# A change to a kernel

A Trainium2 kernel in raw Bass. Each change is traced through the code before it is run; then its result is given, and at the end why.

## The inputs

From the reference program:

~~~python
D_MODEL = 1024
BATCH = 1
SEQ = 512
DEPTH = 1
RET_HEADS = 4
RET_DK = 256
RET_DV = 512
RET_CHUNK = 128
RET_QK_W = RET_HEADS * RET_DK
RET_V_W = RET_HEADS * RET_DV
ATT_GROUPS = ((128, 1), (512, 4), (2048, 16))
N_ATT_GROUPS = len(ATT_GROUPS)
ATT_HEADS_PER_GROUP = 4
ATT_HEAD_DIM = 128
ATT_GROUP_W = ATT_HEADS_PER_GROUP * ATT_HEAD_DIM
N_ATT_HEADS = N_ATT_GROUPS * ATT_HEADS_PER_GROUP
REL_BUCKETS = 32
REL_MAX_DIST = 2048
D_FF = 4 * D_MODEL
N_BRANCHES = 2
RMS_EPS = 1e-6
GN_EPS = 1e-5
ROPE_BASE = 10000.0
IN_SIZES = ([RET_QK_W, RET_QK_W, RET_V_W, RET_V_W]
            + [ATT_GROUP_W] * (3 * N_ATT_GROUPS)
            + [D_MODEL] * N_BRANCHES)
IN_COLS = sum(IN_SIZES)
IN_OFFSETS = [sum(IN_SIZES[:i + 1]) for i in range(len(IN_SIZES) - 1)]
DEPTH_2 = 2
GRID_W = 64
CTX_LEN = 256
N_GROUPS = 4
GROUP_W = D_MODEL // N_GROUPS
HEAD_DIM = 64
N_HEADS = GROUP_W // HEAD_DIM
NA_WIN_ROWS = 8
NA_WIN_COLS = 16
SGU_CHUNK = 128
DIFF_QK_DIM = HEAD_DIM // 2
def setup_inputs(seed=0):
    out = dict(first_inputs(seed))
    for name, value in second_inputs(seed + 1).items():
        if name != "x":
            out[name + "_2"] = value
    return out
def setup_inputs(seed=0):
    import zlib
    import numpy as np
    out = dict(_drawn_inputs(seed))
    spreads = {}
    factors = {'norm1_g': 5.035,
     'ret_gn_g': 8.0,
     'ret_gn_b': 8.0,
     'norm2_g': 3.656,
     'norm1_g_2': 8.0,
     'norm2_g_2': 4.787,
     'na_rpb_2': 38.24,
     'sgu_ln_g_2': 8.0,
     'sgu_ln_b_2': 8.0,
     'sgu_b_2': 8.0,
     'diff_lq1_2': 8.0,
     'diff_lk1_2': 8.0,
     'diff_lq2_2': 8.0,
     'diff_lk2_2': 8.0,
     'diff_subln_g_2': 64.0,
     'final_g_2': 9.058}
    for name, (base, spread) in spreads.items():
        noise = np.random.default_rng([zlib.crc32(name.encode()), seed]).standard_normal(out[name].shape)
        drawn = base * np.exp(spread * noise) if base else spread * noise
        out[name] = __import__('jax').numpy.asarray(drawn.astype(out[name].dtype))
    for name, factor in factors.items():
        out[name] = (out[name] * factor).astype(out[name].dtype)
    return out
~~~

## The kernel

This version passes the check below. Parts that the changes do not touch are left out, as marked.

~~~python
from contextlib import ExitStack
import concourse.bass as bass
from concourse import mybir
F32 = mybir.dt.float32
F32R = mybir.dt.float32r
ALU = mybir.AluOpType
ACT = mybir.ActivationFunctionType
AX = mybir.AxisListType
P = 128
DM = 1024
KT = DM // P
S = 512
# ... lines 13 to 21 left out
NEG = -1e30
# ... lines 23 to 25 left out
GW = 256
HD = 64
NA_ROWS, NA_COLS, GRID = 8, 16, 64
NB_DR, NB_W = 2 * NA_ROWS - 1, 128
NB_ROW = NB_DR * NB_W
DIFF_D = 32
# ... lines 32 to 49 left out
def bc(ap, n):
    return bass.AP(ap.tensor, ap.offset, [ap.ap[0], [0, n], *ap.ap[1:]])
# ... lines 52 to 85 left out
class Item:
    def __init__(self, head, tile, of_ctx, group, pos, size):
        self.head, self.tile, self.ctx, self.group, self.pos, self.size = head, tile, of_ctx, group, pos, size
        self.keys = SC if of_ctx else S + SC
def att_items(l):
    its = [Item(h, t, False, h, t, 4) for h in range(4) for t in range(4)]
# ... lines 92 to 94 left out
def build(nc, d, out):
# ... lines 96 to 103 left out
    ctx = ExitStack()
    with ctx:
        def at(name, shape, dtype, offset):
            return nc.alloc_sbuf_tensor_at(name, shape, dtype, offset=offset)
        def sem(name):
            return ctx.enter_context(nc.semaphore(name))
# ... lines 110 to 118 left out
        ident = at("ident", [P, P], F32, o)
# ... lines 120 to 170 left out
        rpb = [at(f"rpb{i}", [GRID, NB_DR, NB_W], F32, F1 + 8192 * i) for i in range(2)]
# ... lines 172 to 217 left out
        y_sq = at("y_sq", [P, 4, HD], F32, Q2 + 36864)
# ... lines 219 to 230 left out
        subln = at("subln", [P, HD], F32, Q2 + 40608)
        na_mask = at("na_mask", [P, GRID], F32, Q2 + 40864)
# ... lines 233 to 244 left out
        na_bias = at("na_bias", [P, 4, NB_DR - 1, GRID], F32, H0 + 28672)
        qz_hi = [at(f"qz_hi{i}", [P, 2, S], F32R, H0 + 4096 * i) for i in range(2)]
        qz_lo = [at(f"qz_lo{i}", [P, 2, S], F32R, H0 + 8192 + 4096 * i) for i in range(2)]
# ... lines 248 to 260 left out
        PS = ctx.enter_context(nc.psum_tensor("psum", [P, 8, 512], F32))
# ... lines 262 to 301 left out
        acc_free = sem("acc_free")
        merged_a = sem("merged_a")
        sc_done, mx_done, exp_done, p_ready, t_done, pt_ready, apv_done, att_hi_done, att_lo_done = (
            sem(s) for s in ("att_scores", "att_max", "att_exp", "att_p", "att_pt_psum", "att_pt",
                             "att_pv", "att_hi", "att_lo"))
        mf_done, mhi_done, mlo_done = sem("merge_f32"), sem("merge_hi"), sem("merge_lo")
        relu_done, midhi_done, midlo_done = sem("relu_done"), sem("mid_hi_done"), sem("mid_lo_done")
        yt_done, yt_evac, out_done = sem("out_transposed"), sem("out_evac"), sem("out_done")
        v3_t, v2_t, v3_done = sem("vec3_transposed"), sem("vec2_transposed"), sem("vec3_done")
        vrow2_in, lam_in, lam_dot, lam_exp = (sem(n_) for n_ in ("vrow2_in", "lam_in", "lam_dot", "lam_exp"))
        rpb_in, nb_out = [sem("rpb_in0"), sem("rpb_in1")], [sem("nb_out0"), sem("nb_out1")]
        ctx_in, ct_done, ct_read = sem("ctx_in"), sem("ct_done"), sem("ct_read")
        cc_in, rope2_in, ws_in, dft_in, ln_in, bb_in = (
            sem(n_) for n_ in ("cc_in", "rope2_in", "ws_in", "dft_in", "ln_in", "bb_in"))
        f1_done, u_evac, rot_done, rot_read, ws_done, wst_ready, f2_done, f2_read = (
            sem(n_) for n_ in ("f1_done", "u_evac", "rot_done", "rot_read", "ws_done", "wst_ready", "f2_done", "f2_read"))
        mv_ready, lnstd_ready, vn_ready, sg_done, sg_out = (
            sem(n_) for n_ in ("ln_stats", "ln_std_ready", "v_normed", "sgu_mm", "sgu_out"))
        (df_s, df_split, df_mx, df_e1, df_e2, df_comb, df_t, df_pt, df_pv, df_out, ss_ready, ystd_ready, yd_ready, df_hi,
         nqz_ready, nqzhi_done, nk_hi, nk_split) = (
            sem(n_) for n_ in ("df_s1", "df_split", "df_max", "df_e1", "df_e2", "df_comb", "df_t", "df_pt", "df_pv", "df_out",
                               "df_squares", "df_std", "df_normed", "df_hi", "nqz_ready",
# ... lines 324 to 329 stand in the diff
        wada2 = d["ada_w_2"].rearrange("l (k p) n -> l p k n", p=P)
        win2 = d["w_in_2"].rearrange("l (k p) n -> l p k n", p=P)
        wout2 = d["w_out_2"].rearrange("l (k p) n -> l p k n", p=P)
        wf12 = d["w_ff1_2"].rearrange("l (k p) n -> l p k n", p=P)
        wf22 = d["w_ff2_2"].rearrange("l (k p) n -> l p k n", p=P)
        av_dram = nc.dram_tensor("av_scratch", [2, S, 256], F32, kind="Internal").ap()
        u_dram = nc.dram_tensor("u_scratch", [ATT_HEADS, P, UCOLS], F32, kind="Internal").ap()
        win = d["w_in"].rearrange("l (k p) n -> p (l k) n", p=P)
        wro = d["w_ret_out"].rearrange("l (k p) n -> p (l k) n", p=P)
        wao = d["w_att_out"].rearrange("l (k p) n -> p (l k) n", p=P)
        wo = d["w_o"].rearrange("l (k p) n -> p (l k) n", p=P)
        wf1 = d["w_ff1"].rearrange("l (k p) n -> p (l k) n", p=P)
        wf2 = d["w_ff2"].rearrange("l (k p) n -> p (l k) n", p=P)
        wada = d["w_ada"].rearrange("l (k p) n -> p (l k) n", p=P)
        block = ctx.enter_context(nc.Block())
        def feed(sp, load, w1, w2, n0, between=None):
            def first(b, n, p0):
                for j in range(2):
                    load(n + j, (p0 + j) % 2, w1[:, :, bass.ds(512 * b + 256 * j, 256)])
            def second(b, n, p0):
                for j in range(4):
                    load(n + j, (p0 + j) % 2, w2[:, bass.ds(4 * b, 4), 256 * j:256 * j + 256], 4)
# ... lines 352 to 363 left out
        def _(sp):
# ... lines 365 to 368 left out
            def cols(w, c, k0=0, kt=KT):
                return w[:, k0:k0 + kt, bass.ds(c, 256)]
            sp.dma_start(x_tok[:], d["x"].rearrange("b (t p) n -> p (b t) n", p=P)).then_inc(x_in, 16)
            sp.dma_start(ident[:], d["ident"]).then_inc(const_in, 16)
            for name, (r0, rows) in V1.items():
                sp.dma_start(vrow1[r0:r0 + rows], d[name].rearrange("a (r p) -> (a r) p", p=P)).then_inc(vrow_in, 16)
            for name, (r0, rows) in V3.items():
                src = d[name].rearrange("l g p -> (l g) p") if name == "sgu_b_2" else d[name].rearrange("a (r p) -> (a r) p", p=P)
                sp.dma_start(vrow3[r0:r0 + rows], src).then_inc(vrow3_in, 16)
# ... lines 378 to 381 left out
            for j, name in enumerate(("diff_lq1_2", "diff_lk1_2", "diff_lq2_2", "diff_lk2_2")):
                sp.dma_start(lrow[:, j], bass.AP(d[name].tensor, 0, [[0, P], [DIFF_D, 2], [1, DIFF_D]])).then_inc(lam_in, 16)
            for l in range(2):
                for name, (r0, rows) in V2.items():
                    src = d[name].rearrange("l (r p) -> l r p", p=P)[l]
                    sp.dma_start(vrow2[V2_LAYER * l + r0:V2_LAYER * l + r0 + rows], src).then_inc(vrow2_in, 16)
# ... lines 388 to 390 left out
            def ret_head(h, n, with_out, first=False):
# ... lines 392 to 394 left out
                if with_out:
                    for j in range(4):
                        load(n + 2 + j, j % 2, wro[:, bass.ds(4 * h - 4, 4), 256 * j:256 * j + 256], 4)
# ... lines 398 to 406 left out
            with sp.Fori(1, RET_HEADS) as h:
                sp.wait_ge(s_masked, 4 * h)
                sp.dma_start(decay[:], d["decay"][bass.ds(h, 1)].rearrange("a p s -> (a p) s")).then_inc(decay_in, 16)
# ... lines 410 to 438 left out
            for l in range(2):
                n = FU[f"w_in_{l}"]
                for j in range(9):
                    load(n + j, (n + j) % 2, cols(win2[l], 256 * COLUMN[j]))
                    if j == 4:
# ... lines 444 to 447 left out
                        for half, name in enumerate(("sgu_ln_g_2", "sgu_ln_b_2")):
                            sp.dma_start(ln_gb[:, half], bass.AP(d[name].tensor, l * GW, [[0, P], [1, GW]])).then_inc(ln_in, 16)
                        sp.dma_start(subln[:], bass.AP(d["diff_subln_g_2"].tensor, l * HD, [[0, P], [1, HD]])).then_inc(ln_in, 16)
                        sp.dma_start(na_mask[:], d["na_mask"]).then_inc(ln_in, 16)
                def stack(dst, c0, w, src, quads, a, half, landed):
                    r0, t0 = 64 * a + 32 * half, 2 * a + half
                    for q in quads:
                        sp.dma_start(dst[32 * q:32 * q + 32, t0:8:4, c0:c0 + w].bitcast(F32),
                                     src[r0:r0 + 32].bitcast(F32)).then_inc(landed, 16)
# ... lines 457 to 482 left out
                for h in range(4):
                    for up in range(2):
                        src = bass.AP(nb_dram.tensor, (l * 4 + h) * GRID * NB_ROW + (1 - up) * NB_W + GRID - 1,
                                      [[NB_ROW - 1, GRID], [NB_W, NB_DR - 1], [1, GRID]])
                        sp.dma_start(na_bias[up * GRID:(up + 1) * GRID, h], src).then_inc(bb_in, 16)
# ... lines 488 to 491 left out
            for i in range(8):
                sp.wait_ge(yt_evac, i + 1)
                c_ = slice(512 * (i // 4), 512 * (i // 4) + 512)
                sp.dma_start(out.rearrange("b (t p) n -> p (b t) n", p=P)[:, i % 4, c_],
                             x_out[:, i % 4, c_]).then_inc(out_done, 16)
            sp.wait_ge(out_done, 128)
        @block.tensor
        def _(pe):
# ... lines 500 to 571 left out
            pe.transpose(X0[:, 0:V1_ROWS], vrow1[:], ident[0:V1_ROWS, 0:V1_ROWS]).then_inc(vec_t, 1)
            pe.wait_ge(x_in, 16)
            for k in range(KT):
                if k >= 2:
                    pe.wait_ge(xt_read, k - 1)
                for t in range(4):
                    mm = pe.transpose(G[k % 2][:, t * P:(t + 1) * P], x_tok[:, t, k * P:(k + 1) * P], ident[:])
                mm.then_inc(xt_done, 1)
            pe.wait_ge(vrow3_in, 16 * len(V3))
            pe.transpose(X1[:, 0:V3_ROWS], vrow3[:], ident[0:V3_ROWS, 0:V3_ROWS]).then_inc(v3_t, 1)
# ... lines 582 to 595 left out
            def twin_sums(ks):
                s = norm_count[0]
                for k in ks:
                    pe.wait_ge(sq_ready, 8 * s + k + 1)
                    for t in range(4):
                        c_ = 16 * t + 2 * k
                        mm = pe.matmul(X1[:, c_:c_ + 2], n_sq[k % 2][:, t * P:(t + 1) * P], g_sq[:, k, :], start=True, stop=True)
# ... lines 603 to 651 left out
            def ret_head(h, n, with_out, first=False):
# ... lines 653 to 656 left out
                if first:
                    pe.wait_ge(vrow2_in, 16 * 2 * len(V2))
                    pe.transpose(C1[:, P:2 * P], vrow2[:], ident[:]).then_inc(v2_t, 1)
# ... lines 660 to 695 left out
            def bias_table(head):
# ... lines 697 to 702 left out
                def rel_b(i):
                    return bass.AP(rel, i, [rel[:].ap[0], [0, P]])
# ... lines 705 to 728 left out
            def att_transposes(i):
# ... lines 730 to 732 left out
                for t in range(6):
                    dst = X0[:, t * P:(t + 1) * P] if t < 4 else X1[:, (t - 4) * P:(t - 3) * P]
                    mm = pe.transpose(dst, sb[i % 2][:, t * P:(t + 1) * P], ident[:])
# ... lines 736 to 820 left out
            def context_tiles():
                pe.wait_ge(ctx_in, 16)
                for k in range(KT):
                    if k >= 2:
                        pe.wait_ge(ct_read, k - 1)
                    for t in range(2):
                        mm = pe.transpose((X0, C0)[k % 2][:, t * P:(t + 1) * P], c_tok[:, t, k * P:(k + 1) * P], ident[:])
                    mm.then_inc(ct_done, 1)
            feed_forward(FU["ff"], 0, 2, 0, (hs_ready, lambda k: 8 + k + 1), None, "", ahead=context_tiles, twin=True)
            def attention(l, kind, sems, score, values, free, last_copied):
# ... lines 831 to 834 left out
                for i in range(len(its) + 1):
                    if i + 2 < len(its):
                        score(i + 2, its[i + 2])
                    if i:
# ... lines 839 to 841 left out
                        if it.pos == 0 and nt <= 4:
                            free(it)
                        for t in range(nt):
                            mm = pe.matmul(O2[:, it.pos * HD:(it.pos + 1) * HD], pt2[:, t, :],
                                           values[:, t + 6 - nt, it.head * HD:(it.head + 1) * HD], start=t == 0, stop=t == nt - 1)
                        mm.then_inc(pv, 1)
                    if i < len(its):
# ... lines 849 to 852 left out
                        for t in range(it.keys // P):
                            if t == 4 and it.pos == 0:
                                free(it)
                            mm = pe.transpose(T2[:, t * P:(t + 1) * P], sba[i % 2][:, t * P:(t + 1) * P], ident[:])
                        mm.then_inc(done_t, 1)
            for l in range(2):
# ... lines 859 to 911 left out
                for g in range(4):
                    mm = pe.transpose(G[0][:, g * P:(g + 1) * P], ws[:, g, :], ident[:])
# ... lines 914 to 916 left out
                for t in range(T):
                    for g in range(4):
                        c_ = (t % 2) * GW + g * HD
                        mm = pe.matmul(G[1 + t // 2][:, c_:c_ + HD], wst[:, g, :], sgu[:, t, GW + g * HD:GW + (g + 1) * HD],
# ... lines 921 to 941 left out
                def df_score(i, it):
                    tok = slice(it.tile * P, (it.tile + 1) * P)
                    if it.pos == 0:
                        if it.ctx:
# ... lines 946 to 950 left out
                    for half in range(2):
                        t_ = 2 * it.head + half
                        q_ = (qcs if it.ctx else qs)[:, t_, tok]
                        for a_, b_ in ([(S, S + SC)] if it.ctx else [(0, SC), (SC, S + SC)] if half else [(0, S), (S, S + SC)]):
                            c_ = 768 * half + a_ - (S if it.ctx else 0)
                            mm = pe.matmul(S3[i % 2][:, c_:c_ + b_ - a_], q_, ks[:, t_, a_:b_], start=True, stop=True)
# ... lines 957 to 960 left out
                    if l:
                        pe.wait_ge(na_out, g0)
                    if g0 + it.group:
                        pe.wait_ge(df_out, g0 + it.group)
                def na_free(it):
                    pe.wait_ge(df_out, g0 + groups)
                    if g0 + it.group:
                        pe.wait_ge(na_out, g0 + it.group)
                attention(l, "diff", (df_t, df_pt, df_comb, df_pv, df_out), df_score, dfv, df_free, lambda: None)
                def na_score(i, it):
                    c = it.head // 2
                    tok = slice(it.tile * P, (it.tile + 1) * P)
                    dst = S3[i % 2]
                    if it.pos == 0:
                        pe.wait_ge(nqz_ready, g0 + it.group + 1)
                    if i < 2:
                        pe.wait_ge(df_e2, i0 + len(its) - 1 + i)
                    else:
                        pe.wait_ge(na_exp, i0 + i - 1)
                    q_hi, q_lo = (z[it.head % 2][:, c, tok] for z in (qz_hi, qz_lo))
                    if not it.ctx:
                        product(dst[:, 0:S], q_hi, q_lo, nak_hi[:, c, :], nak_lo[:, c, :], True, True)
# ... lines 983 to 988 stand in the diff
                banks = turn_banks(n + 9)
                def turns(dst, c, tiles):
                    for t, tt in enumerate(tiles):
                        if c < 4:
                            src = sgu[:, tt, GW + (c - 2) * P:GW + (c - 1) * P]
                        elif c < 6:
                            src = sgu[:, tt, (c - 4) * P:(c - 3) * P]
                        else:
                            src = y_diff[:, tt, (c - 6) * P:(c - 5) * P]
                        last = pe.transpose(dst[:, t * P:(t + 1) * P], src, ident[:])
                    return last
                for j, c in enumerate(Y_ORDER[2:]):
                    if c == 6:
                        pe.wait_ge(yd_ready, l + 1)
                    elif c == 2:
                        pe.wait_ge(na_out, att_items(l)[2] + its[-1].group + 1)
                    if j >= 4:
                        pe.wait_ge(y_lo, y0 + j - 1)
                    turns(banks[j % 4], c, range(4)).then_inc(ytp_done, 1)
                def context_turns():
                    for j, c in enumerate(Y_ORDER[2:]):
                        last = turns(banks[j // 2][:, 256 * (j % 2):256 * (j % 2) + 256], c, (4, 5))
# ... lines 1011 to 1035 left out
            for half in range(2):
                pe.wait_ge(x_ready, 4 * half + 4)
                for t in range(4):
# ... lines 1039 to 1041 left out
                    for k in range(4):
                        mm = pe.transpose(G[i % 2][:, k * P:(k + 1) * P], X[:, 4 * half + k, t * P:(t + 1) * P], ident[:])
                    mm.then_inc(yt_done, 1)
        @block.scalar
        def _(act):
# ... lines 1047 to 1101 left out
            def token_root(src, tiles, junk):
# ... lines 1103 to 1108 left out
                act.activation(n_std[:, c % 2, 0:tiles], n_ms[:, c % 2, 0:tiles], ACT.Sqrt, bias=eps_t[:, 0:1],
                               scale=1.0 / DM).then_inc(std_ready, 1)
# ... lines 1111 to 1207 left out
            def bias_row(head, r_):
                base = head * P * UCOLS
                src = bass.AP(u_dram.tensor, base + 511 - r_, [[UCOLS - 4, P], [1, S]])
                act.dma_start(bias[:, r_ * S:(r_ + 1) * S], src).then_inc(bias_in[r_], 16)
                if r_ == 0:
                    for g in range(2):
                        src = bass.AP(u_dram.tensor, base + 1024 + 256 * g + 127, [[UCOLS - 1, P], [1, P]])
# ... lines 1215 to 1359 left out
            for l in range(2):
# ... lines 1361 to 1369 left out
                for u in range(9):
# ... lines 1371 to 1376 left out
                    for i, r_ in enumerate((2, 0, 1) if n + u == C_FIRST else range(WITH_CTX[n + u])):
                        act.wait_ge(gemm_done, R(n + u) + i + 1)
                        b_ = result_bank(par, r_)
                        if col in fm:
                            dst = fm[col][0][:, r_, :] if r_ < 2 else fm[col][1][:]
                            act.activation(dst, b_[:] if r_ < 2 else b_[:].rearrange("p (m s) -> p m s", m=2), ACT.Copy,
                                           scale={1: HD ** -0.5, 6: DIFF_D ** -0.5}.get(col, 1.0)).then_inc(psum_free, 1)
# ... lines 1384 to 1408 left out
                    act.copy(y_fo[:, c, 0:257], (X0, X1)[c][:, 0:257]).then_inc(f2_read, 1)
                if wc:
                    act.wait_ge(f2_done, 3)
                    both = C0[:].rearrange("p (c s) -> p c s", c=2)
                    act.mul(f_odd[:, 2, 0:254].rearrange("p (c s) -> p c s", c=2), both[:, :, 129:256], 2.0 ** 0.5)
                    act.mul(y_foc[:, :, 0:129], both[:, :, 0:129], 2.0 ** 0.5).then_inc(f2_read, 1)
                its, i0, g0 = att_items(l)
                N_ = len(its)
                first_of = [it for it in its if it.pos == 0]
                def take_pt(i, it, done_t, pt_ok, pv):
                    act.wait_ge(done_t, i0 + i + 1)
                    if i0 + i:
                        act.wait_ge(pv, i0 + i)
                    nt = it.keys // P
                    act.copy(pt2[:, 0:nt, :], T2[:, 0:it.keys].rearrange("p (t n) -> p t n", t=nt)).then_inc(pt_ok, 1)
                def df_exps(i, it):
                    act.wait_ge(df_mx, i0 + i + 1)
                    if i >= 2:
                        act.wait_ge(df_t, i0 + i - 1)
                    if it.pos == 0 and it.group > 1:
                        act.wait_ge(df_out, g0 + it.group - 1)
                    for half, (dst, done) in enumerate(((sba[i % 2], df_e1), (sbb[i % 2], df_e2))):
# ... lines 1431 to 1439 stand in the diff
                             (naqc if it.ctx else naq)[r_, it.head // 2, :]).then_inc(nqzhi_done, 1)
                df_exps(0, its[0])
# ... lines 1442 to 1451 stand in the diff
                        nqz_his(first_of[0])
                    elif i == N_ - 2:
                        act.copy(nakc_hi[:], nakc[:]).then_inc(nk_hi, 1)
                    take_pt(i, its[i], df_t, df_pt, df_pv)
                for it in first_of[1:4]:
                    nqz_his(it)
                def na_exps(i, it):
                    act.wait_ge(na_mx, i0 + i + 1)
                    if i >= 2:
                        act.wait_ge(na_t, i0 + i - 1)
                    if it.pos == 0 and it.group > 1:
                        act.wait_ge(na_out, g0 + it.group - 1)
                    act.activation(sba[i % 2][:, 0:it.keys], S3[i % 2][:, 0:it.keys], ACT.Exp, bias=stat2[:, i % 2:i % 2 + 1],
                                   accum_out=den[:, it.group % 2, it.pos:it.pos + 1]).then_inc(na_exp, 1)
                na_exps(0, its[0])
                for i in range(N_):
                    if i + 1 < N_:
                        na_exps(i + 1, its[i + 1])
                    if its[i].pos == its[i].size - 1 and its[i].group + 4 < len(first_of):
                        nqz_his(first_of[its[i].group + 4])
                    take_pt(i, its[i], na_t, na_pt, na_pv)
                    if i == 4:
# ... lines 1474 to 1512 left out
        def _(dve):
# ... lines 1514 to 1524 left out
            def add_squares(j):
                s = norm_count[0]
                if j == 0:
                    dve.wait_ge(sq_ready, 8 * s + 2)
                    dve.tensor_tensor(n_acc[:], n_sq[0][:], n_sq[1][:], ALU.add).then_inc(sq_added, 1)
                else:
                    for k in (2 * j, 2 * j + 1):
                        dve.drain()
                        dve.wait_ge(sq_ready, 8 * s + k + 1)
                        dve.tensor_tensor(n_acc[:], n_acc[:], n_sq[k % 2][:], ALU.add).then_inc(sq_added, 1)
            diag_count, root_count, ctx_count = [0], [0], [0]
            def diagonal(r_, tiles):
                diag_count[0] += 1
                dve.scalar_tensor_tensor(out=n_diag[:, 0:tiles, :], in0=bass.AP(r_.tensor, r_.offset, [*r_.ap, [0, P]]),
                                         scalar=float(DM), in1=bc(ident[:], tiles), op0=ALU.mult, op1=ALU.mult
# ... lines 1540 to 1550 left out
            def norm_diag():
# ... lines 1552 to 1554 left out
                dve.tensor_reduce(n_ms[:, c, :], X0[:, 0:32].rearrange("p (t k) -> p t k", k=8)[:, :, 5 if FOLDED[s] else 0:8],
                                  AX.X, ALU.add).then_inc(ms_ready, 1)
                one_over_root(n_rstd[:, c, :])
                diagonal(n_rstd[:, c, :], 4)
            def ctx_diag(bank_):
# ... lines 1560 to 1562 left out
                dve.tensor_reduce(n_ms[:, c, 0:2], bank_[:, 0:16].rearrange("p (t k) -> p t k", k=8), AX.X, ALU.add
# ... lines 1564 to 1566 left out
            def twin_diag():
# ... lines 1568 to 1572 left out
                dve.tensor_reduce(n_ms[:, c, :], sums[:, 0], AX.X, ALU.add).then_inc(ms_ready, 1)
                dve.tensor_reduce(weighted, sums[:, 1], AX.X, ALU.add)
# ... lines 1575 to 1582 left out
            def norm_apply(src, scale, shift, j0, dst_hi=hs_hi, dst_lo=hs_lo, width=S, bank_=X0, ks=range(KT)):
                dve.wait_ge(rstd_ready, diag_count[0])
                for k in range(ks[0], ks[-1] + 2):
                    if k <= ks[-1]:
                        if k >= ks[0] + 2:
                            dve.drain()
                        dve.scalar_tensor_tensor(out=n_t[k % 2][:, 0:width], in0=src[:, k, :], scalar=scale[:, k:k + 1],
                                                 in1=bank_[:, 0:width], op0=ALU.mult, op1=ALU.mult).then_inc(nf_ready, 1)
                    if k > ks[0]:
                        dve.wait_ge(nhi_done, 8 * j0 + k)
                        dve.scalar_tensor_tensor(out=dst_lo[:, k - 1, :], in0=n_t[(k - 1) % 2][:, 0:width],
                                                 scalar=shift[:, k - 1:k], in1=dst_hi[:, k - 1, :].bitcast(F32),
                                                 op0=ALU.add, op1=ALU.subtract).then_inc(hs_ready, 1)
# ... lines 1596 to 1601 left out
            for a, w_ in ((0, ada0[0]), (1, ada0[1]), (3, ada0[3][:, :, 0:256]), (2, ada0[2])):
# ... lines 1603 to 1606 left out
                for k in range(1, KT):
                    dve.drain()
                    last = dve.scalar_tensor_tensor(out=w_[:, 0], in0=w_[:, k], scalar=csil[:, k:k + 1], in1=w_[:, 0],
                                                    op0=ALU.mult, op1=ALU.add)
# ... lines 1611 to 1613 left out
            dve.tensor_tensor(mod1[:, 0:16], C1[:, 0:16], vec1[:, 8:24], ALU.add)
            dve.drain()
            dve.scalar_tensor_tensor(out=scale1[:, 0, :], in0=mod1[:, 8:16], scalar=1.0, in1=vec1[:, 56:64],
                                     op0=ALU.add, op1=ALU.mult).then_inc(mod_ready, 1)
            dve.drain()
            norm_apply(X, scale1[:, 0, :], mod1[:, 0:8], 0)
            def lam_and_sums():
# ... lines 1621 to 1623 left out
                dve.tensor_reduce(lam[:, 0:4], ldot[:].rearrange("p a b c -> p (a b) c"), AX.X, ALU.add).then_inc(lam_dot, 1)
                dve.wait_ge(v3_done, 2)
                dve.wait_ge(lam_exp, 1)
                for l in range(2):
                    dve.tensor_scalar(lam[:, l:l + 1], lam[:, l:l + 1], lam[:, 2 + l:3 + l], LAM_INIT[l], ALU.subtract, ALU.add)
# ... lines 1629 to 1631 left out
            def ada_slot(s, i=None, two=True):
# ... lines 1633 to 1637 left out
                for kk in range(2):
# ... lines 1639 to 1641 left out
                    for v in range(2 if two else 1):
                        c_ = csil2[:, v, k:k + 1] if two else csil[:, k:k + 1]
                        if k == 0:
                            last = dve.tensor_scalar(acc[:, v, :], ada_raw[par][:, kk, :], c_, None, ALU.mult)
                        else:
                            last = dve.scalar_tensor_tensor(out=acc[:, v, :], in0=ada_raw[par][:, kk, :], scalar=c_,
                                                            in1=acc[:, v, :], op0=ALU.mult, op1=ALU.add)
                last.then_inc(ada_sum, 1)
            def ada_take1(g):
                dve.wait_ge(ada_mm, g + 1)
                dve.tensor_tensor(mod1[:, bass.ds(16 + 4 * g, 4)], C1[:, 0:4], vec1[:, bass.ds(24 + 4 * g, 4)],
                                  ALU.add).then_inc(ada_evac, 1)
            def ada_take2(g, l):
                dve.wait_ge(ada_mm, g + 1)
                c0 = 4 * g - (80 if l else 32)
                for v in range(2):
                    last = dve.tensor_tensor(mod2[l][:, v, bass.ds(c0, 4)], (X1 if l else C1)[:, 4 * v:4 * v + 4],
                                             vec2[:, l, bass.ds(c0, 4)], ALU.add)
# ... lines 1660 to 1670 left out
            def z_f32(h):
# ... lines 1672 to 1674 left out
                for e in range(4):
                    dve.scalar_tensor_tensor(out=ro[:, e, :], in0=ro[:, e, :], scalar=vec1[:, bass.ds(64 + 4 * h + e, 1)],
                                             in1=gn_rstd[:], op0=ALU.mult, op1=ALU.mult)
                dve.drain()
                for e in range(4):
                    last = dve.scalar_tensor_tensor(out=ro[:, e, :], in0=ro[:, e, :], scalar=vec1[:, bass.ds(80 + 4 * h + e, 1)],
                                                    in1=sgate[:, e, :], op0=ALU.add, op1=ALU.mult)
# ... lines 1682 to 1685 left out
            def rotate(n, t):
# ... lines 1687 to 1695 left out
                last = dve.tensor_tensor(qk_rot[:, t + 1, :], qk_rot[:, t + 1, :], rope_t[1][:], ALU.add)
# ... lines 1697 to 1699 left out
            def centre_v(n):
                dve.wait_ge(psum_free, R(n + 3) + 2)
                dve.tensor_reduce(stat2[:, 0:4], rv[:], AX.X, ALU.add)
# ... lines 1703 to 1705 left out
                for t in range(4):
                    last = dve.tensor_scalar(rv[:, t, :], rv[:, t, :], stat2[:, 4 + t:5 + t], None, ALU.add)
                last.then_inc(v_centred, 1)
            def acc_add(n, m, q):
                dve.wait_ge(psum_free, R(n) + m + 1)
                return dve.tensor_tensor(accr[:, q, :], accr[:, q, :], acc_t[m][:], ALU.add)
            def ret_head(h, n, with_out):
# ... lines 1713 to 1750 left out
                dve.tensor_tensor(qk_rot[:, 0:2, :], qk_rot[:, 0:2, :], qk_rot[:, 2:4, :], ALU.add)
                dve.drain()
                dve.tensor_tensor(qk_rot[:, 0, :], qk_rot[:, 0, :], qk_rot[:, 1, :], ALU.add).then_inc(gsq_done, 1)
# ... lines 1754 to 1777 left out
            dve.scalar_tensor_tensor(out=scale1[:, 1, :], in0=mod1[:, 32:40], scalar=1.0, in1=vec1[:, 96:104],
                                     op0=ALU.add, op1=ALU.mult)
            SCALE = float(DH) ** -0.5
            def att_max(i):
# ... lines 1782 to 1787 left out
                for c0, c1, b_ in ((0, S, bias[:, r * S:(r + 1) * S]), (S, S + 2 * P, bias_g[head % 2][:])):
                    dve.scalar_tensor_tensor(out=s_[:, c0:c1], in0=s_[:, c0:c1], scalar=SCALE, in1=b_, op0=ALU.mult, op1=ALU.add)
# ... lines 1790 to 1819 left out
            def residual(n, par, j, nr, gates, sec=0, ahead_of_ctx=None):
                for r_ in range(nr):
# ... lines 1822 to 1824 left out
                    if r_ < 2:
                        q = 2 * j + r_
                        last = dve.scalar_tensor_tensor(out=X[:, q, :], in0=G[2 * par + r_][:], scalar=gates[0][:, q:q + 1],
                                                        in1=X[:, q, :], op0=ALU.mult, op1=ALU.add)
                    else:
                        for m in range(2):
                            q = 2 * j + m
                            last = dve.scalar_tensor_tensor(out=CX[:, q, :], in0=CB[par][:, 256 * m:256 * m + 256],
                                                            scalar=gates[1][:, q:q + 1], in1=CX[:, q, :], op0=ALU.mult, op1=ALU.add)
# ... lines 1834 to 1837 left out
            for j in range(4):
                u = FU["att_out"] + j
                lo(u + 1, (u + 1) % 2, 4 if j < 3 else KT)
                for m in range(2):
# ... lines 1842 to 1845 left out
                    dve.tensor_tensor(accr[:, q, :], accr[:, q, :], acc_t[m][:], ALU.add).then_inc(mf_done, 1)
# ... lines 1847 to 1880 left out
            def scales(l, which, c0):
                for v in range(2):
                    dve.scalar_tensor_tensor(out=scale2[:, which, v, :], in0=mod2[l][:, v, c0:c0 + 8], scalar=1.0,
                                             in1=vec2[:, l, 48 + 8 * which:56 + 8 * which], op0=ALU.add, op1=ALU.mult)
                dve.drain()
            def feed_forward(n0, end, sec, nr, mf, gates, suffix):
                def part(name, k, i=None):
                    if suffix is not None:
                        ada_part(name + suffix, k, i)
                def second(n, nxt, name, k0, i=None, last=False, early=False):
                    for j in range(4):
                        nxt(j)
                        part(name, k0 + j, i)
# ... lines 1894 to 1905 left out
                with dve.Fori(0, 3) as i:
                    for q in range(2):
# ... lines 1908 to 1911 left out
                        def body(j, q=q, nx=nx):
                            nx(j)
                            part("ff_body", 6 * q + j, i)
# ... lines 1915 to 1919 left out
                def tail(j):
                    lx(n0 + 39 + j)
                    part("ff_tail", j)
# ... lines 1923 to 1934 left out
            for l in range(2):
# ... lines 1936 to 1964 left out
                def rotate(j):
# ... lines 1966 to 1971 left out
                    dve.tensor_tensor(src, src, rot_t[:], ALU.add).then_inc(rot_read, 1)
# ... lines 1973 to 1976 left out
                def gate_norm():
                    dve.wait_ge(lnstd_ready, l + 1)
                    dve.wait_ge(ln_in, 64 * (l + 1))
# ... lines 1980 to 1987 left out
                    dve.tensor_tensor(v_, v_, bc(ln_gb[:, 0, :], T), ALU.mult)
                    dve.drain()
                    dve.tensor_tensor(v_, v_, bc(ln_gb[:, 1, :], T), ALU.add).then_inc(vn_ready, 1)
                def mirrored(dst, odd, n_):
                    even = dst[:, 1:n_]
                    back = dst[:, 2 * n_ - 1:2 * n_]
                    dve.tensor_tensor(bass.AP(back.tensor, back.offset, [back.ap[0], [-1, n_ - 1]]), even, odd, ALU.subtract)
                    dve.tensor_tensor(even, even, odd, ALU.add)
# ... lines 1996 to 2019 left out
                for tt in range(T // 2):
                    dve.wait_ge(sg_done, 3 * l + tt + 1)
                    for g in range(4):
                        u_ = sgu[:, 2 * tt:2 * tt + 2, g * HD:(g + 1) * HD]
                        src = G[1 + tt][:].rearrange("p (t n) -> p t n", t=2)[:, :, g * HD:(g + 1) * HD]
                        last = dve.scalar_tensor_tensor(out=u_, in0=src, scalar=vec3[:, 24 + 4 * l + g:25 + 4 * l + g], in1=u_,
                                                        op0=ALU.add, op1=ALU.mult)
# ... lines 2027 to 2029 left out
                first_of = [it for it in its if it.pos == 0]
# ... lines 2031 to 2034 left out
                def df_mix(i, it):
                    dve.wait_ge(df_e2, i0 + i + 1)
                    d1, d2 = (dden[:, it.group % 2, half, it.pos:it.pos + 1] for half in range(2))
# ... lines 2038 to 2042 left out
                    dve.scalar_tensor_tensor(out=p1, in0=sbb[i % 2][:, 0:it.keys], scalar=drec[:, 1:2], in1=p1,
                                             op0=ALU.mult, op1=ALU.add).then_inc(df_comb, 1)
                def items_before(it):
                    return sum(x.size for x in its if x.pos == 0 and x.group <= it.group)
                def take(it, exps, sums, pv, dst, outs):
# ... lines 2048 to 2052 left out
                    dve.tensor_tensor(dst, O2[:, 0:it.size * HD].rearrange("p (t n) -> p t n", t=it.size),
                                      bass.AP(r_.tensor, r_.offset, [*r_.ap, [0, HD]]), ALU.mult).then_inc(outs, 1)
                def df_dst(it):
                    t0 = 4 if it.ctx else 0
                    return y_diff[:, t0:t0 + it.size, it.head * HD:(it.head + 1) * HD]
                def df_take(it):
                    take(it, df_e1, dden[:, it.group % 2, 0, :], df_pv, df_dst(it), df_out)
                def df_squares(it):
                    t0 = 4 if it.ctx else 0
                    dst = df_dst(it)
                    dve.tensor_tensor(y_sq[:, 0:it.size, :], dst, dst, ALU.mult)
                    dve.drain()
                    return dve.tensor_reduce(y_ss[:, t0:t0 + it.size, it.head], y_sq[:, 0:it.size, :], AX.X, ALU.add)
                df_max(0, its[0])
                df_max(1, its[1])
                for i in range(N_):
                    df_mix(i, its[i])
                    if i < T // 2:
                        dve.wait_ge(f2_read, 3 * l + i + 1)
                        if i < 2:
                            mirrored(y_fo[:, i], f_odd[:, i, 0:255], 256)
                        else:
                            for c in range(2):
                                mirrored(y_foc[:, c], f_odd[:, 2, 127 * c:127 * c + 127], 128)
                    if i + 2 < N_:
# ... lines 2078 to 2090 stand in the diff
                    dve.tensor_reduce(stat2[:, i % 2:i % 2 + 1], S3[i % 2][:, 0:it.keys], AX.X, ALU.max,
                                      negate=True).then_inc(na_mx, 1)
                def na_take(it):
                    t0 = 4 if it.ctx else 0
                    take(it, na_exp, den[:, it.group % 2, :], na_pv,
                         sgu[:, t0:t0 + it.size, GW + it.head * HD:GW + (it.head + 1) * HD], na_out)
                def nqz_los(it):
                    dve.wait_ge(nqzhi_done, g0 + it.group + 1)
                    r_ = slice(HD * (it.head % 2), HD * (it.head % 2 + 1))
                    w_ = SC if it.ctx else S
                    dve.tensor_tensor(qz_lo[it.head % 2][r_, it.head // 2, 0:w_], (naqc if it.ctx else naq)[r_, it.head // 2, :],
                                      qz_hi[it.head % 2][r_, it.head // 2, 0:w_].bitcast(F32), ALU.subtract).then_inc(nqz_ready, 1)
                dve.wait_ge(nk_hi, 2 * l + 1)
                dve.tensor_tensor(nak_lo[:], nak[:], nak_hi[:].bitcast(F32), ALU.subtract).then_inc(nk_split, 1)
# ... lines 2105 to 2112 stand in the diff
                yv = y_diff[:, 0:T, :].rearrange("p t (h n) -> p (t h) n", h=4)
                for i in range(N_):
                    if i < 3:
                        nqz_los(first_of[i + 1])
                    if 3 <= i < 3 + len(first_of):
                        last = df_squares(first_of[i - 3])
                        if i - 3 == len(first_of) - 1:
                            last.then_inc(ss_ready, 1)
                            dve.tensor_tensor(yv, yv, bc(subln[:], 4 * T), ALU.mult)
# ... lines 2122 to 2129 stand in the diff
                        nqz_los(first_of[its[i].group + 4])
                    if i == 6:
                        lo(n + 9, (n + 9) % 2, 4, False)
                    elif i == 8:
                        lo(n + 9, (n + 9) % 2, KT, True, 4)
                    elif i == 12:
                        rv_ = y_std[:, 0:T, :].rearrange("p t h -> p (t h)")
                        dve.wait_ge(ystd_ready, l + 1)
                        dve.tensor_tensor(yv, yv, bass.AP(rv_.tensor, rv_.offset, [*rv_.ap, [0, HD]]), ALU.mult).then_inc(yd_ready, 1)
                na_take(its[-1])
                banks = turn_banks(n + 9)
                for j, c in enumerate(Y_ORDER):
                    dve.wait_ge(y_hi, 12 * l + j + 1)
                    dve.tensor_tensor(hs_lo[:, c, :], y_fo[:, c, :] if j < 2 else banks[(j - 2) % 4][:],
                                      hs_hi[:, c, :].bitcast(F32), ALU.subtract).then_inc(y_lo, 1)
                lo(n + 10, (n + 10) % 2)
                if wc:
                    for j in range(4):
                        c = Y_ORDER[2 * j]
                        dve.wait_ge(y_hi, 8 + j + 1)
                        dve.tensor_tensor(hc_lo[:, c:c + 2, :], banks[j - 1][:].rearrange("p (c s) -> p c s", c=2) if j else y_foc[:],
                                          hc_hi[:, c:c + 2, :].bitcast(F32), ALU.subtract).then_inc(y_lo, 1)
# ... lines 2152 to 2177 left out
        def _(pool):
            def load_ada(w, c, kp, par):
                pool.dma_start(ada_raw[par][:], w[:, 2 * kp:2 * kp + 2, bass.ds(c, 512)]).then_inc(ada_in[par], 16)
# ... lines 2181 to 2192 left out
            def nb_load(i):
                if i >= 2:
                    pool.wait_ge(nb_out[i % 2], 16 * (i // 2))
                src = bass.AP(d["na_rpb_2"].tensor, i * NB_DR * (2 * NA_COLS - 1),
                              [[0, GRID], [2 * NA_COLS - 1, NB_DR], [1, 2 * NA_COLS - 1]])
                pool.dma_start(rpb[i % 2][:, :, GRID - NA_COLS:GRID + NA_COLS - 1], src).then_inc(rpb_in[i % 2], 16)
            def nb_store(i):
                pool.wait_ge(rpb_in[i % 2], 16 * (i // 2 + 1))
                pool.dma_start(nb_dram[i // 4, i % 4], rpb[i % 2][:].rearrange("p r w -> p (r w)")).then_inc(nb_out[i % 2], 16)
            for s in range(56, 80):
                pool.wait_ge(ada_sum, s - 1)
                load_ada(wada2[0], 512 * ((s - 32) // 4), s % 4, s % 2)
                if s == 57:
                    pool.wait_ge(hs_ready, 16)
                    for buffer in rpb:
                        pool.memset(buffer[:], 0.0)
                    pool.drain()
                    nb_load(0)
                elif 58 <= s < 66:
                    i = s - 58
                    if i < 7:
                        nb_load(i + 1)
                    nb_store(i)
            loads(wada2[1], 0, 80, 4)
# ... lines 2217 to 2222 stand in the diff
                half = drec[:, 4:5]
                pool.wait_ge(ss_ready, l + 1)
                pool.memset(half, -0.5)
# ... lines 2226 to 2236 stand in the diff
    f = np.float32
    c = {"ident": np.eye(P, dtype=f)}
    half = RET_DK // 2
    inv = (np.float64(10000.0) ** (-np.arange(half, dtype=np.float64) / half)).astype(f)
    ang = (np.arange(S, dtype=f)[None, :] * inv[:, None]).astype(np.float64)
    c["rope1"] = np.stack([np.cos(ang), np.sin(ang)], axis=1).astype(f)
    log_g = np.log1p(-(2.0 ** (-5.0 - np.arange(RET_HEADS))))
    rel = np.arange(S)[None, :] - np.arange(P)[:, None]
    c["decay"] = np.stack([np.where(rel >= 0, np.exp(lg * np.maximum(rel, 0)), 0.0) for lg in log_g]).astype(f) * f(RET_DK ** -0.5)
    oh = np.zeros((33, UCOLS), f)
    def bucket(dist):
        big = 16 + (np.log(f(max(dist, 1)) / f(16)) / f(np.log(2048 / 16)) * f(16)).astype(np.int32)
        return dist if dist < 16 else min(int(big), 31)
    for col in range(1024):
        dist = 511 - col
        if 0 <= dist <= 128:
            oh[bucket(dist), col] = 1
        else:
            oh[32, col] = NEG
    for g, dil, every in ((0, 4, 1), (1, 4, 4)):
        for col in range(256):
            m = 127 - col
# ... lines 2259 to 2265 left out
    c["dft"] = (np.stack([np.cos(ang), -np.sin(ang)]) / np.sqrt(S * HD)).astype(f)
    k = np.arange(HD)
    ang = 2 * np.pi * ((k[:, None] * k[None, :]) % HD) / HD
# ... lines 2269 to 2285 left out
    c["na_mask"] = np.tile(np.where(inside, 0.0, NEG), (2, 1)).astype(f)
# ... lines 2287 to 2305 left out
~~~

## The check

Each version is built for the chip and then run in the instruction-level simulator with its race detector on. The run must end, and the outputs must be finite and agree with the reference within bounds. A version can fail by a data race, a semaphore race, a deadlock, NaN or inf, wrong values, a read of memory that it has not written, or a refusal by the build. The simulator fills memory that was never written with NaN and refuses most reads of bytes that still belong to an earlier tile.

## Change 1, to the kernel above

~~~diff
--- before.py
+++ after.py
@@ -324,6 +324,7 @@
                                "nqz_hi_done", "nk_hi", "nk_split"))
         na_s, na_mx, na_exp, na_t, na_pt, na_pv, na_out = (
             sem(n_) for n_ in ("na_s", "na_max", "na_exp", "na_t", "na_pt", "na_pv", "na_out"))
+        qz_zeroed, bias_masked = sem("qz_zeroed"), sem("bias_masked")
         ytp_done, y_hi, y_lo = sem("y_transposed"), sem("y_hi"), sem("y_lo")
         stacked, stacked_c = [sem("stacked0"), sem("stacked1")], sem("stacked_ctx")
         nb_dram = nc.dram_tensor("nb_scratch", [2, 4, GRID, NB_ROW], F32, kind="Internal").ap()
@@ -983,6 +984,7 @@
                     a_ = 0 if it.ctx else S
                     product(dst[:, a_:a_ + SC], q_hi, q_lo, nakc_hi[:, c, :], nakc_lo[:, c, :], True, True).then_inc(na_s, 1)
                 pe.wait_ge(nk_split, 2 * l + 2)
+                pe.wait_ge(qz_zeroed, 4 * l + 4)
                 attention(l, "na", (na_t, na_pt, na_exp, na_pv, na_out), na_score, nav, na_free,
                           lambda: pe.wait_ge(df_pt, i0 + len(its)))
                 y0 = 12 * l
@@ -1431,9 +1433,6 @@
                         act.activation(dst[:, 0:it.keys], S3[i % 2][:, 768 * half:768 * half + it.keys], ACT.Exp,
                                        bias=dneg[:, i % 2, half:half + 1],
                                        accum_out=dden[:, it.group % 2, half, it.pos:it.pos + 1]).then_inc(done, 1)
-                def zero_c(r0):
-                    c_ = ident[r0:r0 + HD, 0:1]
-                    return bass.AP(c_.tensor, c_.offset, [c_.ap[0], [0, 2], [0, S]])
                 def nqz_his(it):
                     r_ = slice(HD * (it.head % 2), HD * (it.head % 2 + 1))
                     act.copy(qz_hi[it.head % 2][r_, it.head // 2, 0:SC if it.ctx else S],
@@ -1442,10 +1441,6 @@
                 for i in range(N_):
                     if i + 1 < N_:
                         df_exps(i + 1, its[i + 1])
-                    if 4 <= i < 8:
-                        odd = i % 2
-                        z = (qz_hi if i < 6 else qz_lo)[odd][HD * (1 - odd):HD * (2 - odd)]
-                        act.activation(z, zero_c(HD * (1 - odd)), ACT.Copy, scale=0.0)
                     if i == N_ - 4:
                         act.copy(nak_hi[:], nak[:]).then_inc(nk_hi, 1)
                     elif i == N_ - 3:
@@ -2078,13 +2073,12 @@
                         df_max(i + 2, its[i + 2])
                     if i and its[i - 1].pos == its[i - 1].size - 1:
                         df_take(its[i - 1])
-                def mask_bias(h):
-                    dve.tensor_tensor(na_bias[:, h], na_bias[:, h], bc(na_mask[:], NB_DR - 1), ALU.add)
-                    dve.drain()
                 def na_max(i, it):
                     dve.wait_ge(na_s, i0 + i + 1)
                     if not it.ctx:
                         r0 = 6 - 2 * it.tile
+                        if it.pos == 0:
+                            dve.wait_ge(bias_masked, 4 * l + it.head + 1)
                         dve.tensor_tensor(S3[i % 2][:, 0:S], S3[i % 2][:, 0:S],
                                           na_bias[:, it.head, r0:r0 + 8, :].rearrange("p r c -> p (r c)"), ALU.add)
                         dve.drain()
@@ -2105,8 +2099,6 @@
                 nqz_los(first_of[0])
                 dve.wait_ge(nk_hi, 2 * l + 2)
                 dve.tensor_tensor(nakc_lo[:], nakc[:], nakc_hi[:].bitcast(F32), ALU.subtract).then_inc(nk_split, 1)
-                dve.wait_ge(bb_in, 128 * (l + 1))
-                mask_bias(0)
                 df_take(its[-1])
                 na_max(0, its[0])
                 na_max(1, its[1])
@@ -2122,8 +2114,6 @@
                     if i and its[i - 1].pos == its[i - 1].size - 1:
                         na_take(its[i - 1])
                     if i + 2 < N_:
-                        if its[i + 2].pos == 0 and not its[i + 2].ctx:
-                            mask_bias(its[i + 2].head)
                         dve.wait_ge(na_exp, i0 + i + 1)
                         na_max(i + 2, its[i + 2])
                     if its[i].pos == its[i].size - 1 and its[i].group + 4 < len(first_of):
@@ -2217,6 +2207,16 @@
             for kp in range(2):
                 pool.wait_ge(ada_sum, 96 + kp - 1)
                 load_ada(wada2[1], 2048, kp, kp)
+            def zero_queries(l):
+                pool.wait_ge(df_comb, 24 * l + 4)
+                for part in (qz_hi, qz_lo):
+                    for odd in range(2):
+                        pool.memset(part[odd][HD * (1 - odd):HD * (2 - odd)].bitcast(F32), 0.0).then_inc(qz_zeroed, 1)
+            def mask_biases(l):
+                pool.wait_ge(bb_in, 128 * (l + 1))
+                pool.wait_ge(ln_in, 64 * (l + 1))
+                for h in range(4):
+                    pool.tensor_tensor(na_bias[:, h], na_bias[:, h], bc(na_mask[:], NB_DR - 1), ALU.add).then_inc(bias_masked, 1)
             def diff_rstd(l):
                 T = 4 if l else 6
                 v_, r_ = (z[:, 0:T, :].rearrange("p t h -> p (t h)") for z in (y_ss, y_std))
@@ -2226,11 +2226,15 @@
                 pool.tensor_scalar(v_, v_, 1.0 / HD, RMS_EPS, ALU.mult, ALU.add)
                 pool.drain()
                 pool.tensor_tensor(r_, v_, bass.AP(half.tensor, half.offset, [half.ap[0], [0, 4 * T]]), ALU.pow).then_inc(ystd_ready, 1)
+            zero_queries(0)
+            mask_biases(0)
             diff_rstd(0)
             for kp in range(2, 4):
                 pool.wait_ge(ada_sum, 96 + kp - 1)
                 load_ada(wada2[1], 2048, kp, kp % 2)
             loads(wada2[1], 2560, 100, 7)
+            zero_queries(1)
+            mask_biases(1)
             diff_rstd(1)
 def constants():
     import numpy as np
~~~

### Trace

1. The hunks, in the diff's order.
- Hunk 1: two new semaphores, `qz_zeroed` and `bias_masked`.
- Hunk 2: PE waits `qz_zeroed >= 4*l+4` before the "na" attention.
- Hunks 3 and 4: ScalarE loses `zero_c` and the four zeroing activations at i = 4..7, which wrote the unused 64-partition halves of `qz_hi` and `qz_lo` as F32R.
- Hunk 5: VectorE loses `mask_bias`. `na_max` waits `bias_masked >= 4*l+head+1` at `pos == 0`.
- Hunk 6: VectorE loses `wait_ge(bb_in, 128*(l+1))` and `mask_bias(0)`.
- Hunk 7: VectorE loses the in-loop `mask_bias` calls, each with its `drain()`.
- Hunk 8: GpSimd gains `zero_queries`, four memsets through `.bitcast(F32)`, and `mask_biases`, four in-place adds on `na_bias`.
- Hunk 9: both are called ahead of `diff_rstd(l)`.

2. Counts. The passing offsets `y0 = 12*l` and `T = 4 if l else 6` show that only layer 0 has context tiles. The printed line gives 16 items, and 4 heads × 2 context tiles give 8 more, so layer 0 has 24. The tail of `att_items` is left out, but 24 agrees with the new `24*l+4`. `df_comb` rises once per `df_mix`, so the wait is met after item 3 of layer 0 (value 4) and item 3 of layer 1 (value 28 of 40). `qz_zeroed` reaches 4 and then 8, and PE waits for 4 and 8. `bias_masked` reaches 1..4 and 5..8, which are the values `na_max` asks for. `bb_in` gets 8 DMAs × 16 = 128 per layer, and `ln_in` gets 4 × 16 = 64. Every wait is reachable, and the DMA waits are for whole per-layer totals.

3. Partitions of the zeroing. For odd = 0 the memset covers partitions 64:128 of buffer 0, and for odd = 1 partitions 0:64 of buffer 1. `nqz_his` and `nqz_los` write `r_ = slice(HD*(head%2), ...)`, which is 0:64 of buffer 0 and 64:128 of buffer 1. The writers are disjoint, and the regions equal those of the removed activations. PE reads all 128 partitions in `na_score`, after both `qz_zeroed` and `nqz_ready`.

4. Can the memset overwrite bytes still in use? `qz_hi` and `qz_lo` take H0..H0+16383 and are placed by offset, so the region may have earlier tenants.
- The removed activation at i = 4 came after `take_pt(3)`, which waits `df_t >= i0+4`. PE's transpose of item 3 is gated on `df_comb`, passed in `sems`, though that wait line is left out.
- The new gate `df_comb >= i0+4` is one link earlier in the same chain. `df_mix(3)` waits `df_e2 >= i0+4`, which follows `df_mx` and PE's `df_score` of item 3.
- Matmuls complete in program order according to the Trainium skill's "TensorE: Matmul & The Clock Gate". All input-projection matmuls, and the previous layer's `na_score` reads of `qz_*`, precede that score, so they are done.
- The other tenants of H0 are left out. The printed lines show no conflict.

5. GpSimd's neighbours. The four memsets touch four distinct regions, and the four adds touch `na_bias[:, 0..3]` and read only `na_mask`. No GpSimd instruction reads what the previous one wrote, so the lack of a barrier between Q7 cores does no harm here. `diff_rstd` begins with `wait_ge(ss_ready, l+1)` and works on other tensors. All operands are in SBUF, which GpSimd may access. `na_mask` and `na_bias` both start at partition 0 with 128 partitions.

6. Ordering of `na_bias` and `na_mask`.
- The adds follow `bb_in` and `ln_in` at their full counts, so both tensors have landed.
- VectorE reads head h only after `bias_masked >= 4l+h+1`. Pipelined completions on one engine raise the count in turn, and head 0 of layer 0 needs 1 while head 3 of layer 1 needs 8.
- The removed `bb_in` wait is replaced through GpSimd: DMA, `bb_in`, add, `bias_masked`, `na_max`.
- Layer 1's DMA rewrites `na_bias` and `na_mask`. Its guards are left out. GpSimd's layer-0 adds all precede `bias_masked >= 4`, which VectorE passes at item 12, before the rest of its layer-0 work, so a guard on later VectorE progress covers them.

7. The removed drains. In the loop, the drain of `mask_bias` stood before `wait_ge(na_exp, ...)` and `na_max`, at heads 1..3 only. `na_max` touches `S3` and `stat2`, guarded by `na_s` and `na_exp`, and reads `na_bias`, which that drain ordered after VectorE's own add and which `bias_masked` now guards; it ran without that drain on all other trips. The drain after `nakc_lo` preceded `df_take`, which reads `O2` and `dden`, not `nakc_lo`. Its first lines are left out. `nakc_lo` is published by `nk_split`.

8. Is there a cycle through GpSimd's queue?
- Layer 0: the new calls come after the `ada_sum` waits for 95 and 96, which `diff_rstd(0)` already stood behind while VectorE needed `ystd_ready` at i = 12. The need now arises at `na_max(0)`, some trips earlier. No `ada_slot` call is printed in the attention loops, and the body at 2122–2129 shows none.
- Layer 1: the calls follow the remaining loads, which wait on `ada_sum` from earlier VectorE work.
- `df_comb`, `bb_in` and `ln_in` do not depend on PE's "na" phase in the printed lines.
- No cycle appears.

9. Type of the zeroing write. `qz_hi` and `qz_lo` are declared `F32R` and feed `product` as matmul operands.
- The passing code writes them as F32R: `act.copy(qz_hi[...])`, `dve.tensor_tensor(qz_lo[...])`, and the removed activation with `scale=0.0`. The new memset writes them as F32.
- Does the build refuse an F32 write into an F32R matmul operand? The Trainium skill's "DMA: Bandwidth & Descriptors" says a float32r DMA destination always casts, which explains the bitcasts in `stack`. There, `dst[...].bitcast(F32)` is written by DMA into `qs`/`ks`-like tiles that PE reads directly in `df_score`. The `stack` calls are left out, so that link is likely and not printed.
- For compute-engine producers the Trainium skill does not say. Zero has the same bits in either view, and both are 4 bytes wide, so alignment and values are unaffected.
- This stays an open risk resting on builder behaviour, and no printed line shows a refusal.

10. Values. The sum `na_bias + na_mask` is the same fp32 add, done once per layer on freshly loaded data. NEG = -1e30 stays finite, and the zeros are exact.

11. Weighing. No printed line gives a race, an unreachable count or a cycle.
- The riskiest new access is the GpSimd memset into H0. It is closed against earlier readers by `pool.wait_ge(df_comb, 24*l+4)` and against PE by `pe.wait_ge(qz_zeroed, 4*l+4)`.
- The first remaining risk is a build refusal of the F32 write into an F32R operand.
- The second is an unprinted tenant of H0 read by ScalarE or a DMA.
- Neither follows from the code as printed, so the version is expected to pass.

Verdict before the run: it passes the check (chance of passing: 62 in 100).

### Result

The version failed with a data race.

~~~text
RaceCondition: Serialization hazard (Pool instruction with Q7 core 0 writing SBUF partitions 64-79 then Pool instruction with Q7 core 4 writing SBUF partitions 64-79): the earlier instruction is Pool instruction #123 and engine Pool is only synchronized with Pool instructions through #64 when the current instruction issues; two Q7 cores both reading, or both writing, the same 16 SBUF partitions at the same time can corrupt data and hang the Pool engine (seen on trn2 hardware). Make the Pool engine wait for the earlier instruction's completion before it issues the current one.
Earlier instruction:
I-20251 :  PL Memset out=[dt.float32@qz_lo0_202_set+65536:[[1024, 64], [1, 1024]]] mode=Const constant=0  update:S[qz_zeroed]++1
Current instruction:
I-20255 :  PL TensorTensor wait:S[ln_in]>=64 out=[dt.float32@na_bias_199_set:[[3584, 128], [1, 896]]] in=[dt.float32@na_bias_199_set:[[3584, 128], [1, 896]], dt.float32@na_mask_185_set:[[64, 128], [0, 14], [1, 64]]] op=AluOpType.add  update:S[bias_masked]++1
~~~

## Trying a fix

The message pairs Pool memset I-20251 on `qz_lo[0]`, partitions 64:128, with add I-20255 on `na_bias`, partitions 0:128. Cores are counted from an operand's start partition, so core 0 writes 64-79 in the memset and core 4 writes them in the add. `zero_queries` issues four memsets; `mask_biases` then waits only for `bb_in` and `ln_in`, DMA counts that say nothing of the memsets' completion. Pool is synchronized only through #64, before #123. Change 1's move of both jobs to GpSimd set this off. The repair must order Pool behind all four memsets: `qz_zeroed >= 4*l+4`, awaited at the head of `mask_biases`. Among themselves the memsets use cores 0-3 on disjoint halves or on the same mapping, and the adds share one mapping.

~~~diff
--- before.py
+++ after.py
@@ -2214,4 +2214,5 @@
                         pool.memset(part[odd][HD * (1 - odd):HD * (2 - odd)].bitcast(F32), 0.0).then_inc(qz_zeroed, 1)
             def mask_biases(l):
+                pool.wait_ge(qz_zeroed, 4 * l + 4)
                 pool.wait_ge(bb_in, 128 * (l + 1))
                 pool.wait_ge(ln_in, 64 * (l + 1))
~~~

Each layer's four memsets raise `qz_zeroed` to 4 and 8, so the new wait is reachable and the first add follows their completion. Before layer 1's memsets, `df_comb >= 28` comes after VectorE's layer-0 wait for `ystd_ready`, so the 128-partition power op is complete. No new cycle arises, since the memsets wait only for `df_comb`. Unprinted guards on the layer-1 reload of `na_bias` and the remaining `ada_sum` waits could still hide a second fault. Chance of passing: 82 in 100.

The patched version passed the check.

The run confirms that the added wait removes the reported race and that no second fault shows; the patched version was not run on a chip. The patch cures the fault and gives up the overlap of the first add with the memsets. "Must order Pool behind all four memsets" is too strong: `4 * l + 3` already covers both 64:128 memsets, and the fourth has the adds' core mapping. The diff changes no other place.

## Why change 1 failed

The rule comes from the message: two Q7 cores must not both write, or both read, one 16-partition group at once, even in different tensors. Before the change ScalarE zeroed the halves that start at partition 64 and VectorE added the mask, so neither job ran on Q7 cores. The message reports corruption and hangs on trn2 hardware.

The trace in hindsight. Step 5 visited the pair and closed it wrongly: "No GpSimd instruction reads what the previous one wrote, so the lack of a barrier between Q7 cores does no harm here." It assumed that read-after-write on shared bytes is the only hazard between cores, and it never mapped cores to partitions.

The deciding facts were already on the page: step 3 has the `odd = 0` memsets on partitions 64:128, and step 5 itself has `na_bias` starting at partition 0 with 128 partitions. Step 11's "No printed line gives a race" falls with step 5.

The counts in steps 2 and 4 recount correctly. The build refusal feared in step 9 did not occur: the failing version reached the simulator, and the patched version keeps `.bitcast(F32)`. It also keeps the `df_comb` gate, and the check found no conflict in H0.

To carry over. When work moves to GpSimd, list the start partition and span of each instruction and its neighbours. Where two of them start at different partitions, in either order, and both write or both read some of the same partitions, different Q7 cores can serve those partitions. Check then for a drain or a wait on the earlier one's completion, even if the tensors differ.
